# A change to a kernel

A Trainium2 kernel in raw Bass. Each change is traced through the code before it is run; then its result is given, and at the end why.

## The inputs

From the reference program:

~~~python
D_MODEL = 1024
BATCH = 1
SEQ = 512
DEPTH = 1
HEAD_DIM = 64
ATTN_SCALE = HEAD_DIM ** -0.5
QBLK = 128
A_HEADS = 8
A_LATENT = 128
IDX_HEADS = 8
IDX_DIM = 64
IDX_SCALE = (IDX_HEADS * IDX_DIM) ** -0.5
TOPK_MAX = 256
B_HEADS = 4
C_GROUPS = ((128, 1), (512, 4), (2048, 16))
C_HEADS_PER_GROUP = 4
C_HEADS = C_HEADS_PER_GROUP * len(C_GROUPS)
N_BUCKETS = 32
MAX_DISTANCE = 2048
N_BIAS_HEADS = A_HEADS + B_HEADS + C_HEADS
D_FF = -(-8 * D_MODEL // (3 * 256)) * 256
N_BRANCH = 3
IN_SPLITS = (A_HEADS * HEAD_DIM, A_LATENT, IDX_HEADS * IDX_DIM, IDX_DIM, IDX_HEADS,
             B_HEADS * 2 * HEAD_DIM, B_HEADS * 2 * HEAD_DIM, B_HEADS * 2 * HEAD_DIM,
             C_HEADS * HEAD_DIM, C_HEADS * HEAD_DIM, C_HEADS * HEAD_DIM,
             D_MODEL, D_MODEL, D_MODEL)
IN_WIDTH = sum(IN_SPLITS)
EPS = 1e-6
kernel_name = 'hybrid_dsa_diff_dilated_gated_block'
_drawn_inputs = setup_inputs
def setup_inputs(seed: int = 0) -> dict:
    key = jax.random.key(seed)
    ks = jax.random.split(key, 24)
    f32 = jnp.float32
    nrm = lambda k, shape, s: jax.random.normal(k, shape, f32) * s
    gain = lambda k, shape: 1.0 + 0.02 * jax.random.normal(k, shape, f32)
    L, D = DEPTH, D_MODEL
    return {
        'x': nrm(ks[0], (BATCH, SEQ, D), 1.0),
        'c': nrm(ks[1], (BATCH, D), 1.0),
        'w_ada': nrm(ks[2], (L, D, 6 * D), D ** -0.5),
        'b_ada': nrm(ks[3], (L, 6 * D), 0.02),
        'g_norm1': gain(ks[4], (L, D)),
        'w_in': nrm(ks[5], (L, D, IN_WIDTH), D ** -0.5),
        'w_uk': nrm(ks[6], (L, A_HEADS, HEAD_DIM, A_LATENT), HEAD_DIM ** -0.5),
        'w_uv': nrm(ks[7], (L, A_HEADS, A_LATENT, HEAD_DIM), A_LATENT ** -0.5),
        'g_kv': gain(ks[8], (L, A_LATENT)),
        'lam_q1': nrm(ks[9], (L, HEAD_DIM), 0.1),
        'lam_k1': nrm(ks[10], (L, HEAD_DIM), 0.1),
        'lam_q2': nrm(ks[11], (L, HEAD_DIM), 0.1),
        'lam_k2': nrm(ks[12], (L, HEAD_DIM), 0.1),
        'g_subln': gain(ks[13], (L, 2 * HEAD_DIM)),
        'w_branch_a': nrm(ks[14], (L, A_HEADS * HEAD_DIM, D), (A_HEADS * HEAD_DIM) ** -0.5),
        'w_branch_b': nrm(ks[15], (L, B_HEADS * 2 * HEAD_DIM, D), (B_HEADS * 2 * HEAD_DIM) ** -0.5),
        'w_branch_c': nrm(ks[16], (L, C_HEADS_PER_GROUP * HEAD_DIM, D), (C_HEADS_PER_GROUP * HEAD_DIM) ** -0.5),
        'w_out': nrm(ks[17], (L, D, D), D ** -0.5),
        'g_norm2': gain(ks[18], (L, D)),
        'w_gate_up': nrm(ks[19], (L, D, 2 * D_FF), D ** -0.5),
        'w_down': nrm(ks[20], (L, D_FF, D), D_FF ** -0.5),
        'rel_bias': nrm(ks[21], (N_BUCKETS, N_BIAS_HEADS), 0.5),
        'g_final': gain(ks[22], (D,)),
    }
def setup_inputs(seed=0):
    import zlib
    import numpy as np
    out = dict(_drawn_inputs(seed))
    spreads = {}
    factors = {'g_norm1': 4.097,
     'g_kv': 8.0,
     'lam_q1': 22.987,
     'lam_k1': 34.566,
     'lam_k2': 40.128,
     'g_subln': 28.778,
     'g_norm2': 4.641,
     'g_final': 8.138,
     'lam_q2': 8.0}
    for name, (base, spread) in spreads.items():
        noise = np.random.default_rng([zlib.crc32(name.encode()), seed]).standard_normal(out[name].shape)
        drawn = base * np.exp(spread * noise) if base else spread * noise
        out[name] = __import__('jax').numpy.asarray(drawn.astype(out[name].dtype))
    for name, factor in factors.items():
        out[name] = (out[name] * factor).astype(out[name].dtype)
    return out
~~~

## The kernel

This version passes the check below. Parts that the changes do not touch are left out, as marked.

~~~python
from contextlib import ExitStack
import concourse.bass as bass
from concourse import mybir
F32 = mybir.dt.float32
F32R = mybir.dt.float32r
ALU = mybir.AluOpType
ACT = mybir.ActivationFunctionType
P = 128
D = 1024
S = 512
KT = D // P
NBLK = S // P
DH = 64
A_H, B_H, C_H = 8, 4, 4
DFF = 2816
FT = DFF // P
CW = 256
TOPK = 128
ROUNDS = TOPK // 8
EPS = 1e-6
ATTN_SCALE = DH ** -0.5
IDX_SCALE = (8 * 64) ** -0.5
LAM_INIT = 0.8 - 0.6
BIG = 1e30
UNSEEN = -3.0e38
TAKEN = -3.4e38
COL_AQ, COL_AKV, COL_IQ, COL_IKW = 0, 512, 640, 1152
COL_BQ, COL_BK, COL_BV = 1224, 1736, 2248
COL_CQ, COL_CK, COL_CV = 2760, 3528, 4296
COL_Z = 5064
W_AB, W_C0, W_C1 = 640, 384, 256
ROW_AB, ROW_C0, ROW_C1, ROW_C2, ROW_W = 0, 640, 1024, 1280, 1536
CH_A, CH_CQK, CH_CV, CH_BQK, CH_BV, CH_Z, CH_OUT, CH_GU, CH_DN, CH_END = 0, 6, 12, 14, 18, 20, 44, 48, 70, 82
TL_A, TL_CQK, TL_CV, TL_ATT = 0, 14, 26, 34
MIX_C1, MIX_A, MIX_B, N_MIX = 16, 32, 64, 80
N_STEP = 88
STEP_OC = 48
NL_RING, NLB_RING = 4, 7
def transposed_upto(v):
    return min(v - 3 if v < MIX_B else v - 2, N_MIX - 1)
def multiplied_upto(v):
    return min((v - 3 if v < MIX_B else v - 2) - 1, N_MIX - 1)
def transposes_at(v):
    return range(max(transposed_upto(v - 1) + 1, 0), transposed_upto(v) + 1)
def products_at(v):
    return range(max(multiplied_upto(v - 1) + 1, 0), multiplied_upto(v) + 1)
def subs_of(v):
    return [v] if v < MIX_B else [MIX_B + 2 * (v - MIX_B), MIX_B + 2 * (v - MIX_B) + 1]
def mix_of(k):
    return k if k < MIX_B else MIX_B + (k - MIX_B) // 2
def blk_of(v):
    return v // 4 if v < MIX_A else v % 4
def width_of(v):
    if v < MIX_C1:
        return P if v < 4 else 2 * P
    if v < MIX_A:
        return 2 * P
    return P * (v % 4 + 1)
def qlat_at(v):
    return (v - 30) // 4 if 30 <= v < 62 and (v - 30) % 4 == 0 else None
def uv_after(p):
    return (p - 36) // 4 if 36 <= p <= 64 and p % 4 == 0 else None
def ob_at(v):
    return (v - 73) // 4 if 73 <= v <= 85 and (v - 73) % 4 == 0 else None
def dense_at(v):
    if v >= 32:
        return None
    half_ = range(4) if v % 2 == 0 else range(4, 8)
    if v < 16:
        return ("bqk", v // 2), half_
    return ("bv", v // 2 - 8), half_
def chunk_starting_at(v):
    return {0: 14, 4: 15, 8: 16, 12: 17, 16: 18, 24: 19}.get(v)
def attention_tiles():
    names = []
    for v in range(N_STEP):
        if qlat_at(v) is not None:
            names.append(("qlat", qlat_at(v)))
        if v == STEP_OC:
            names += [("oc", 0), ("oc", 1)]
        if dense_at(v) is not None and v % 2 == 0:
            names.append(dense_at(v)[0])
        for p in products_at(v):
            if uv_after(p) is not None:
                names.append(("uv", uv_after(p)))
        if ob_at(v) is not None:
            names.append(("ob", ob_at(v)))
    return {n: TL_ATT + t for t, n in enumerate(names)}
ATT_TILE = attention_tiles()
TL_Z = TL_ATT + len(ATT_TILE)
TL_OUT = TL_Z + 48
TL_GU = TL_OUT + 8
TL_DN = TL_GU + 44
assert TL_Z % 2 == 0
def use(n, i=0, per=0):
    assert per % 2 == 0
    return n % 2, n // 2 + (per // 2) * i
def hybrid_block(nc, a, out):
    ctx = ExitStack()
    def place(name, at_kb, shape, dt=F32):
        return nc.alloc_sbuf_tensor_at(name, shape, dt, offset=16512 + int(at_kb * 1024))
    def sem(name):
        return ctx.enter_context(nc.semaphore(name))
    with ctx:
# ... lines 105 to 113 left out
        R = 84.5
# ... lines 115 to 138 left out
        bqk = place("bqk", R + 69, [P, 8, S])
        bv = place("bv", R + 85, [P, NBLK, 2 * CW])
# ... lines 141 to 184 left out
        def col(n):
            taken[0] += n
            assert taken[0] <= 768
            return cst[:, taken[0] - n:taken[0]]
# ... lines 189 to 201 left out
        def bank(name):
            return ctx.enter_context(nc.psum_tensor(name, [P, S], F32))
# ... lines 204 to 208 left out
        rows_ab = nc.dram_tensor("rows_ab", [A_H + B_H, P, W_AB], F32, kind="Internal").ap()
        rows_c0 = nc.dram_tensor("rows_c0", [C_H, P, W_C0], F32, kind="Internal").ap()
        rows_c1 = nc.dram_tensor("rows_c1", [C_H, P, W_C1], F32, kind="Internal").ap()
        rows_c2 = nc.dram_tensor("rows_c2", [C_H, P, W_C1], F32, kind="Internal").ap()
        far_dram = nc.dram_tensor("far_rows", [S, CW + 8], F32, kind="Internal").ap()
# ... lines 214 to 310 left out
        def wait_tile_made(eng, t, i=0, per=0):
            b, k = use(t, i, per)
            eng.wait_ge(tile_made[b], k + 1)
        def xt_bank(kt):
            return [s_ps[0], s_ps[1], t_ps[0], t_ps[1]][kt % 4]
        def wait_tile_out(eng, t):
            b, k = use(t)
            eng.wait_ge(tile_out[b], k + 1)
        def nl_of(k):
            if k < MIX_B:
                return nl[k % NL_RING], (k - NL_RING if k >= NL_RING else None)
            j = k - MIX_B
            b = (nlb + nl)[j % NLB_RING]
            if j < 3:
                return b, None
            return b, (MIX_B - 7 + j if j < 7 else mix_of(k - NLB_RING))
        def table_of(v):
            w = width_of(v)
            if v < MIX_C1:
                return tab_near[:, v % 4, 2 * P - w:2 * P]
            if v < MIX_A:
                return tab_far[:, v % 4, :]
            return tab[(v // 4) % 2][:, S - w:S]
        w_in = a["w_in"][0]
        def cols(c0, n):
            return w_in[:, c0:c0 + n].rearrange("(k p) n -> p k n", p=P)
        @block.sync
        def _(sp):
            n_loaded = [0, 0]
            def load(n, parts):
                s, k = use(n)
                if k:
                    sp.wait_ge(w_split[s], k)
                for kt, c0, src in parts:
                    sp.dma_start(w_raw[s][:, 0:kt, c0:c0 + src.shape[2]], src).then_inc(w_loaded[s], 16)
                    n_loaded[s] += 1
# ... lines 347 to 376 left out
            sp.dma_start(w_uv[:], a["w_uv"][0].rearrange("h c e -> c h e")).then_inc(wu_in, 16)
            def toeplitz(rows, first, n_rows, w):
                pitch = rows.shape[2]
                dims = [[pitch - 1, P]] + ([[P * pitch, n_rows]] if n_rows > 1 else []) + [[1, w]]
                return bass.AP(tensor=rows.tensor, offset=first * P * pitch + P - 1, ap=dims)
# ... lines 382 to 393 left out
            for n in range(A_H + B_H):
                if n < 2:
                    sp.wait_ge(shifted, MIX_C1)
                elif n - 2 < A_H:
                    sp.wait_ge(shifted, MIX_A + 4 * (n - 1))
                else:
                    sp.wait_ge(shifted, MIX_B + 8 * (n - 1 - A_H))
# ... lines 401 to 407 left out
                def load_z(j, src, kt=KT):
                    s, k = use(CH_Z + j, i, 6)
                    sp.wait_ge(w_split[s], k)
                    if j == 1:
                        sp.sem_inc(z_step, 1)
                        sp.wait_ge(ob_scaled, B_H)
                    sp.dma_start(w_raw[s][:, 0:kt, :], src.rearrange("(k p) n -> p k n", p=P)) \
                        .then_inc(w_loaded[s], 16)
                def load_ada_z(j):
                    if j < 2:
                        sp.wait_ge(mod_made, i + 2)
                    else:
                        sp.wait_ge(ada2_added, 8 * i + 2 * (j - 1))
                    sp.dma_start(ada2[j % 2][:], a["w_ada"][0][2 * j * P:2 * (j + 1) * P, bass.ds(i * D + 2 * D, D)]
                                 .rearrange("(k p) n -> p k n", p=P)).then_inc(ada2_in[j % 2], 16)
# ... lines 423 to 432 left out
            def load_main(n, src):
                s, k = use(n)
                sp.wait_ge(w_split[s], k)
                sp.dma_start(w_raw[s][:, 0:src.shape[0] // P, :], src.rearrange("(k p) n -> p k n", p=P)) \
                    .then_inc(w_loaded[s], 16)
# ... lines 438 to 452 left out
            for b in range(NBLK):
                for half_ in range(2):
                    sp.wait_ge(o_done[half_], b + 1)
                    sp.dma_start(out[0, b * P:(b + 1) * P, half_ * 512:(half_ + 1) * 512],
                                 o_nat[:, b, half_ * 512:(half_ + 1) * 512]).then_inc(stored, 16)
            sp.wait_ge(stored, 16 * 2 * NBLK)
        @block.gpsimd
        def _(pool):
# ... lines 461 to 475 left out
            def power(n, dst, src, w):
                pool.wait_ge(pow_in, n)
                pool.tensor_tensor(dst, src, half[:, 0:w], ALU.pow).then_inc(pow_out, 1)
# ... lines 479 to 481 left out
            def mask_table(v):
                h, i = divmod(v - MIX_A, 4)
                if i == 0:
                    return
                w = width_of(v)
                off = P * i * (i + 1) // 2 - P
                pool.wait_ge(tab_in[h % 2], 16 * (h // 2 + 1))
                pool.wait_ge(mask_ready, 1)
                pool.wait_ge(shifted, max(v - 1, MIX_A))
                pool.tensor_tensor(tm[v % 2][:, 0:w], table_of(v), score[:, off:off + w], ALU.add) \
                    .then_inc(masked, 1)
            for v in range(MIX_A - 1, MIX_B + 16 + 1):
                if MIX_A <= v + 1 < MIX_B:
                    mask_table(v + 1)
                if MIX_A <= v - 1 < MIX_B:
                    pool.wait_ge(recip_made, v - MIX_A)
                    b = nl_of(v - 1)[0][:, 0:width_of(v - 1)]
                    pool.tensor_scalar(b, b, recip[:, v - 1:v], 1.0, ALU.mult, ALU.mult).then_inc(normed, 1)
                if MIX_B <= v - 1 < N_MIX:
                    k = subs_of(v - 1)[1]
                    pool.wait_ge(recip_made, v - MIX_A)
                    b = nl_of(k)[0][:, 0:width_of(v - 1)]
                    pool.tensor_scalar(b, b, recip[:, k:k + 1], 1.0, ALU.mult, ALU.mult).then_inc(normed, 1)
# ... lines 505 to 508 left out
            def add_squares(m, total, src, made):
                pool.wait_ge(made, m + 1)
                n = 2 + 2 * (total + m)
                if m:
                    pool.tensor_tensor(sq_t[:], src, src, ALU.mult).then_inc(pool_seq, 1)
                    pool.wait_ge(pool_seq, n + 1)
                    pool.tensor_tensor(sq_acc[:], sq_acc[:], sq_t[:], ALU.add).then_inc(pool_seq, 1)
                else:
                    pool.tensor_tensor(sq_acc[:], src, src, ALU.mult).then_inc(pool_seq, 2)
                pool.wait_ge(pool_seq, n + 2)
# ... lines 519 to 527 left out
        def _(pe):
            def chunk_ready(n, i=0, per=0):
                s, k = use(n, i, per)
                pe.wait_ge(w_split[s], k + 1)
                return s
            def tile_start(t, i=0, per=0):
                b, k = use(t, i, per)
                if t >= 2:
                    pe.wait_ge(tile_out[b], k)
                return b
            def project(s, t, x_hi, x_lo, kts, m0, mw=P, i=0, per=0, first=True, last=True, ready=None):
                b = tile_start(t, i, per) if first else use(t, i, per)[0]
                for n, (kw, kx) in enumerate(kts):
                    wh, wl = w_hi[s][:, kw, m0:m0 + mw], w_lo[s][:, kw, m0:m0 + mw]
                    start, stop = first and n == 0, last and n == len(kts) - 1
                    if ready is not None:
                        pe.wait_ge(ready, n + 1)
                    pe.matmul(tile_ps[b][0:mw, :], wh, x_hi[:, kx, :], start=start, stop=False)
                    pe.matmul(tile_ps[b][0:mw, :], wh, x_lo[:, kx, :], start=False, stop=False)
                    mm = pe.matmul(tile_ps[b][0:mw, :], wl, x_hi[:, kx, :], start=False, stop=stop)
                if last:
                    mm.then_inc(tile_made[b], 1)
                return mm, b
            straight = [(k, k) for k in range(KT)]
            def project_values(n, t, strided):
                s = chunk_ready(n)
                for r in range(NBLK):
# ... lines 555 to 564 left out
                    mm.then_inc(tile_made[b], 1)
            def project_two(n, t, i=0, per=0, tper=0, mw=(P, P), x=(h_hi, h_lo), kts=straight, ready=None):
                s = chunk_ready(n, i, per)
                for m in range(2):
                    project(s, t + m, *x, kts, m * P, mw[m], i, tper, ready=None if m else ready)
            def mod_columns(sums, n, m0, i=0):
                for m in range(n):
                    mm = pe.matmul(mod_ps[:, bass.ds(m0 + m + 8 * i, 1)], sums[:, m * P:(m + 1) * P], ones[:, 0:1],
                                   start=True, stop=True)
                mm.then_inc(mod_made, 1)
# ... lines 575 to 624 left out
            def near(t, h):
                return cqk[DH * (h % 2):DH * (h % 2) + DH, t + h // 2, :]
            def scores(k):
                v = mix_of(k)
                w, i = width_of(v), blk_of(v)
                if k >= 2:
                    pe.wait_ge(shifted, k - 1)
                ps = s_ps[k % 2]
                if v < MIX_C1:
                    h = v % 4
                    mm = pe.matmul(ps[:, 0:w], near(0, h)[:, i * P:(i + 1) * P],
                                   near(6, h)[:, (i + 1) * P - w:(i + 1) * P], start=True, stop=True)
                elif v < MIX_A:
                    h, r = v % 4, (v - MIX_C1) // 4
                    for g in range(2):
                        mm = pe.matmul(ps[:, g * P:(g + 1) * P],
                                       near(2 + 2 * g, h).rearrange("p (t r) -> p r t", r=4)[:, r, :],
                                       near(8 + 2 * g, h).rearrange("p (t r) -> p r t", r=4)[:, r, :],
                                       start=True, stop=True)
                elif v < MIX_B:
                    h = (v - MIX_A) // 4
                    if i == 0:
                        wait_tile_out(pe, ATT_TILE["qlat", h])
                    mm = pe.matmul(ps[:, 0:w], qlat[h % 2][:, i * P:(i + 1) * P], kv_T[:, 0:w], start=True, stop=True)
                else:
                    h, m = (v - MIX_B) // 4, k % 2
                    mm = pe.matmul(ps[:, 0:w], bqk[DH * m:DH * m + DH, h, i * P:(i + 1) * P],
                                   bqk[DH * m:DH * m + DH, 4 + h, 0:w], start=True, stop=True)
                mm.then_inc(scores_made, 1)
            def transpose_probs(v):
                if v < MIX_A:
                    pe.wait_ge(exped, v + 1)
                elif v < MIX_B:
                    pe.wait_ge(normed, v - MIX_A + 1)
                else:
                    pe.wait_ge(mixed, v - MIX_B + 1)
                if v >= 2:
                    pe.wait_ge(pt_ready, v - 1)
                src = nl_of(subs_of(v)[0])[0]
                for j in range(width_of(v) // P):
                    mm = pe.transpose(t_ps[v % 2][:, j * P:(j + 1) * P], src[:, j * P:(j + 1) * P], ident[:])
                mm.then_inc(transposed, 1)
            def times_values(v):
                pe.wait_ge(pt_ready, v + 1)
                g = v // 4
                if v % 4 == 0 and g >= 2:
                    if v < MIX_A + 8:
                        pe.wait_ge(o_read[g % 2], g // 2)
                    elif v < MIX_B + 8:
                        pe.wait_ge(olat_in, g - 2 - MIX_A // 4 + 1)
                    else:
                        pe.wait_ge(ob_scaled, g - 2 - MIX_B // 4 + 1)
                o, p_t, nj = o_ps[g % 2], pt[v % 2], width_of(v) // P
                for j in range(nj):
                    p_j, flags = p_t[:, j * P:(j + 1) * P], dict(start=j == 0, stop=j == nj - 1)
                    if v < MIX_C1:
                        h, i = v % 4, v // 4
                        mm = pe.matmul(o[:, h * DH:(h + 1) * DH], p_j, cv[:, i + 1 - nj + j, h * DH:(h + 1) * DH],
                                       **flags)
                    elif v < MIX_A:
                        h, r = v % 4, (v - MIX_C1) // 4
                        c0 = CW * (1 + j) + h * DH
                        mm = pe.matmul(o[:, h * DH:(h + 1) * DH], p_j, cv[:, r, c0:c0 + DH], **flags)
                    elif v < MIX_B:
                        i = v % 4
                        mm = pe.matmul(o[:, i * P:(i + 1) * P], kv_nat[:, j, :], p_j, **flags)
                    else:
                        h, i = (v - MIX_B) // 4, v % 4
                        mm = pe.matmul(o[:, i * P:(i + 1) * P], p_j, bv[:, j, h * P:(h + 1) * P], **flags)
                if v % 4 == 3:
                    mm.then_inc(o_made[g % 2], 1)
                else:
                    mm.then_inc(pt_used, 1)
            def latent_queries(h):
                b = tile_start(ATT_TILE["qlat", h])
                if h == 0:
                    pe.wait_ge(wu_in, 32)
                d0 = DH * (h % 2)
                pe.matmul(tile_ps[b][:], w_uk[d0:d0 + DH, h // 2, :], aq_T[d0:d0 + DH, h // 2, :],
                          start=True, stop=True).then_inc(tile_made[b], 1)
            def up_values(h):
                b = tile_start(ATT_TILE["uv", h])
                pe.wait_ge(olat_in, h + 1)
                pe.matmul(tile_ps[b][0:DH, :], w_uv[:, h, :], olat[:], start=True, stop=True) \
                    .then_inc(tile_made[b], 1)
            def transpose_c(t):
                b = tile_start(ATT_TILE["oc", t])
                pe.wait_ge(oc_mixed, NBLK)
                for r in range(NBLK):
                    mm = pe.transpose(tile_ps[b][:, r * P:(r + 1) * P], o_near[:, r, t * P:(t + 1) * P], ident[:])
                mm.then_inc(tile_made[b], 1)
            def transpose_b(h):
                b = tile_start(ATT_TILE["ob", h])
                pe.wait_ge(ob_scaled, h + 1)
                for r in range(NBLK):
                    mm = pe.transpose(tile_ps[b][:, r * P:(r + 1) * P], olat[:, r * P:(r + 1) * P], ident[:])
                mm.then_inc(tile_made[b], 1)
            def project_b(v):
                if chunk_starting_at(v) is not None:
                    chunk_ready(chunk_starting_at(v))
                (kind, n), kts = dense_at(v)
                t = ATT_TILE[kind, n]
                if kind == "bqk":
                    project((CH_BQK + n // 2) % 2, t, h_hi, h_lo, [(k, k) for k in kts], n % 2 * P,
                            first=v % 2 == 0, last=v % 2 == 1)
                    return
                s, r = (CH_BV + n // 4) % 2, n % 4
                b = tile_start(t) if v % 2 == 0 else t % 2
                for kt in kts:
                    hh, hl = h_hi[:, kt, r * P:(r + 1) * P], h_lo[:, kt, r * P:(r + 1) * P]
                    pe.matmul(tile_ps[b][:, 0:CW], hh, w_hi[s][:, kt, :], start=kt == 0, stop=False)
                    pe.matmul(tile_ps[b][:, 0:CW], hh, w_lo[s][:, kt, :], start=False, stop=False)
                    mm = pe.matmul(tile_ps[b][:, 0:CW], hl, w_hi[s][:, kt, :], start=False, stop=kt == KT - 1)
                if v % 2 == 1:
                    mm.then_inc(tile_made[b], 1)
            for t in (TL_ATT - 2, TL_ATT - 1):
                wait_tile_out(pe, t)
            pe.wait_ge(idx_relu, 24)
            pe.wait_ge(kv_ready, 1)
            for v in range(N_STEP):
                if qlat_at(v) is not None:
                    latent_queries(qlat_at(v))
                if v == STEP_OC:
                    transpose_c(0)
                    transpose_c(1)
                if v == MIX_B:
                    for n in (6, 7):
                        wait_tile_out(pe, ATT_TILE["bv", n])
                if v < N_MIX:
                    for k in subs_of(v):
                        scores(k)
                if dense_at(v) is not None:
                    project_b(v)
                for t in transposes_at(v):
                    transpose_probs(t)
                for p in products_at(v):
                    times_values(p)
                    if uv_after(p) is not None:
                        up_values(uv_after(p))
                if ob_at(v) is not None:
                    transpose_b(ob_at(v))
            wait_tile_out(pe, TL_Z - 2)
            wait_tile_out(pe, TL_Z - 1)
            with pe.Fori(0, 4) as i:
                four, two = straight[0:4], straight[0:2]
                project_two(CH_Z + 0, TL_Z + 0, i, 6, 12)
                project_two(CH_Z + 1, TL_Z + 2, i, 6, 12, x=(oa_hi, oa_lo), kts=four)
                project_two(CH_Z + 2, TL_Z + 4, i, 6, 12)
                project_two(CH_Z + 3, TL_Z + 6, i, 6, 12, x=(ob_hi, ob_lo), kts=four)
                project_two(CH_Z + 4, TL_Z + 8, i, 6, 12)
                pe.wait_ge(ada2_added, 8 * i + 8)
                mod_columns(ada2_sum, 8, 16, i)
                project_two(CH_Z + 5, TL_Z + 10, i, 6, 12, x=(oc_hi, oc_lo), kts=two)
            for m in range(KT):
                if m % 2 == 0:
# ... lines 780 to 788 left out
            def sum_squares(n):
                pe.wait_ge(squared, n)
                for r in range(NBLK):
                    mm = pe.matmul(t_ps[0][:, r:r + 1], sq_acc[:, r * P:(r + 1) * P], ones[:, 0:1],
                                   start=True, stop=True)
                mm.then_inc(ssq_made, 1)
# ... lines 795 to 813 left out
            for b in range(NBLK):
                for half_ in range(2):
# ... lines 816 to 819 left out
                    if n >= 4:
                        pe.wait_ge(o_done[half_], b - 1)
                    for j in range(4):
                        mm = pe.transpose(ps[:, j * P:(j + 1) * P],
# ... lines 824 to 826 left out
        def _(act):
            def make_hi(n, t_before, i=0, per=0, tper=0, used=None, kt=KT):
                s, k = use(n, i, per)
                act.wait_ge(w_loaded[s], (k + 1) * 16 + (16 if s == 0 and n >= 2 else 0))
                if used is not None:
                    act.wait_ge(dn_used, used)
                elif t_before is not None:
                    wait_tile_made(act, t_before, i, tper)
                nc.scalar.activation(w_hi[s][:, 0:kt, :], w_raw[s][:, 0:kt, :], ACT.Copy).then_inc(w_hi_made[s], 1)
            def evacuate(t, dst, scale=1.0, i=0, per=0, width=S, parts=P):
                wait_tile_made(act, t, i, per)
                b = t % 2
                nc.scalar.activation(dst, tile_ps[b][0:parts, 0:width], ACT.Copy, scale=scale) \
                    .then_inc(tile_out[b], 1)
# ... lines 841 to 902 left out
            with act.Fori(0, 3) as i:
                for j, scale in enumerate((-ATTN_SCALE, 1.0)):
                    make_hi(CH_CQK + j + 1, TL_CQK + 2 * j - 1, i, 2, 4)
                    for m in range(2):
                        evacuate(TL_CQK + 2 * j + m, cqk[:, bass.ds(i * 2 + 6 * j + m, 1), :], scale, i, 4)
            make_hi(13, TL_CV - 1)
            for r in range(NBLK):
                evacuate(TL_CV + r, cv[:, r, CW:2 * CW], width=CW)
            make_hi(14, TL_CV + 3)
            for r in range(NBLK):
                evacuate(TL_CV + 4 + r, cv[:, r, 2 * CW:3 * CW], width=CW)
            def exponentials(k):
                act.wait_ge(shifted, k + 1)
                b = nl_of(k)[0][:, 0:width_of(mix_of(k))]
                act.activation(b, b, ACT.Exp, bias=negmax[:, k:k + 1], scale=-1.0,
                               accum_out=expsum[:, k:k + 1]).then_inc(exped, 1)
            def copy_transposed(v):
                w = width_of(v)
                act.wait_ge(transposed, v + 1)
                if v >= 2:
                    u = v - 2
                    if u % 4 == 3:
                        act.wait_ge(o_made[u // 4 % 2], u // 4 // 2 + 1)
                    else:
                        act.wait_ge(pt_used, u + 1 - (u + 1) // 4)
                act.activation(pt[v % 2][:, 0:w], t_ps[v % 2][:, 0:w], ACT.Copy).then_inc(pt_ready, 1)
            def split_hi(name, dst, parts=P, scale=1.0):
                t = ATT_TILE[name]
                wait_tile_made(act, t)
                act.activation(dst, tile_ps[t % 2][0:parts, :], ACT.Copy, scale=scale).then_inc(att_hi, 1)
            for v in range(N_STEP):
                if v < N_MIX:
                    for k in subs_of(v):
                        exponentials(k)
                if v and dense_at(v - 1) is not None and v % 2 == 0:
                    (kind, n), _ = dense_at(v - 1)
                    if kind == "bqk":
                        evacuate(ATT_TILE["bqk", n], bqk[:, n // 2 // 2 * 2 + n // 2 % 2 * 4 + n % 2, :],
                                 1.0 if n // 2 % 2 else -ATTN_SCALE)
                    else:
                        evacuate(ATT_TILE["bv", n], bv[:, n % 4, n // 4 * CW:(n // 4 + 1) * CW], width=CW)
                if v and chunk_starting_at(v - 1) is not None and v < 24:
                    n = chunk_starting_at(v - 1)
                    make_hi(n + 1, TL_CV + 7 if v == 1 else ATT_TILE[dense_at(v - 2)[0]])
                if qlat_at(v) is not None:
                    h = qlat_at(v)
                    evacuate(ATT_TILE["qlat", h], qlat[h % 2][:])
                if v == 42:
                    act.wait_ge(c_dif_made, 1)
                    act.activation(c_exp2, c_dif, ACT.Exp).then_inc(c_exped, 1)
                for t in transposes_at(v):
                    copy_transposed(t)
                for p in products_at(v):
                    if MIX_A <= p < MIX_B and p % 4 == 3:
                        g = p // 4
                        act.wait_ge(o_made[g % 2], g // 2 + 1)
                        if p > MIX_A + 3:
                            wait_tile_made(act, ATT_TILE["uv", (p - MIX_A) // 4 - 1])
                        act.activation(olat[:], o_ps[g % 2][:], ACT.Copy).then_inc(olat_in, 1)
                    if MIX_B <= p and p % 4 == 3:
                        g, h = p // 4, (p - MIX_B) // 4
                        act.wait_ge(o_made[g % 2], g // 2 + 1)
# ... lines 965 to 969 left out
                                .then_inc(ob_sq, 1)
                for p in products_at(v - 1):
                    if uv_after(p) is not None:
                        h = uv_after(p)
                        d0 = DH * (h % 2)
                        split_hi(("uv", h), oa_hi[d0:d0 + DH, h // 2, :], DH)
                if v == STEP_OC:
                    split_hi(("oc", 0), oc_hi[:, 0, :])
                    split_hi(("oc", 1), oc_hi[:, 1, :])
                if ob_at(v) is not None:
                    split_hi(("ob", ob_at(v)), ob_hi[:, ob_at(v), :], scale=g_sub_s)
                if v == N_MIX - 1:
                    make_hi(20, ATT_TILE["bv", 7])
            with act.Fori(0, 4) as i:
                def gates(j, dst, after):
                    for m in range(2):
                        b, k = use(TL_Z + after + m, i, 12)
                        act.wait_ge(tile_out[b], k + 1)
                        t = TL_Z + 2 * j + m
                        wait_tile_made(act, t, i, 12)
                        act.activation(dst[:, m, :], tile_ps[t % 2][:], ACT.Sigmoid).then_inc(tile_out[t % 2], 1)
                make_hi(CH_Z + 1, TL_Z - 1, i, 6, 12, kt=4)
                gates(0, sig_a, -2)
                make_hi(CH_Z + 2, TL_Z + 1, i, 6, 12)
                make_hi(CH_Z + 3, TL_Z + 3, i, 6, 12, kt=4)
                gates(2, sig_b, -6)
                make_hi(CH_Z + 4, TL_Z + 5, i, 6, 12)
                make_hi(CH_Z + 5, TL_Z + 7, i, 6, 12, kt=2)
                gates(4, sig_a, 2)
                make_hi(CH_Z + 6, TL_Z + 9, i, 6, 12)
                for m in range(2):
                    act.wait_ge(merged, 2 * i + m + 1)
                    act.activation(mg_hi[:, bass.ds(2 * i + m, 1), :], mg[:, m, :], ACT.Copy).then_inc(mg_hi_made, 1)
            act.wait_ge(mod2_ready, 1)
            for m in range(KT):
                if m % 2 == 0:
                    make_hi(CH_OUT + m // 2 + 1, TL_OUT + m - 1)
                if m >= 2:
                    act.wait_ge(x1_made, m - 1)
# ... lines 1009 to 1048 left out
        def _(dve):
            steps = [0]
            def link(ins):
                steps[0] += 1
                ins.then_inc(dve_seq, 1)
                dve.wait_ge(dve_seq, steps[0])
            def make_lo(n, i=0, per=0, kt=KT):
                s, k = use(n, i, per)
                dve.wait_ge(w_hi_made[s], k + 1)
                dve.tensor_tensor(w_lo[s][:, 0:kt, :], w_raw[s][:, 0:kt, :], w_hi[s][:, 0:kt, :].bitcast(F32),
                                  ALU.subtract) \
                    .then_inc(w_split[s], 1)
# ... lines 1061 to 1133 left out
            def select_keys(group, done, n_ops, i=0, per=0):
                n = done
                before = {}
                for _ in range(4):
                    for blk in group:
                        c0, w = blocks[blk]
                        if blk in before:
                            dve.wait_ge(topk_seq, before[blk] + per * i)
                            if per:
                                dve.sem_inc(topk_step, 1)
# ... lines 1144 to 1146 left out
                    for blk in group:
                        c0, w = blocks[blk]
                        dve.wait_ge(topk_seq, before[blk] + per * i)
                        if per:
                            dve.sem_inc(topk_step, 1)
# ... lines 1152 to 1168 left out
            def shift(k):
                v = mix_of(k)
                w = width_of(v)
                dve.wait_ge(scores_made, k + 1)
                if k == 0:
                    dve.wait_ge(tab_near_in, 16)
                if k == MIX_C1:
                    dve.wait_ge(tab_far_in, 32)
                table = table_of(v)
                if MIX_A <= v < MIX_B:
                    h, i = divmod(v - MIX_A, 4)
                    if i:
                        dve.wait_ge(masked, 3 * h + i)
                        table = tm[v % 2][:, 0:w]
                    else:
                        dve.wait_ge(tab_in[h % 2], 16 * (h // 2 + 1))
                elif v >= MIX_B and v % 4 == 0:
                    h = (v - MIX_B) // 4 + A_H
                    dve.wait_ge(tab_in[h % 2], 16 * (h // 2 + 1))
                b, before = nl_of(k)
                if before is not None:
                    dve.wait_ge(transposed, before + 1)
                dve.tensor_tensor_reduce(out=b[:, 0:w], in0=s_ps[k % 2][:, 0:w], in1=table, scale=1.0, scalar=3e38,
                                         op0=ALU.add, op1=ALU.min, accum_out=negmax[:, k:k + 1]) \
                    .then_inc(shifted, 1)
            def split_lo(n, name, dst, hi, parts=P, scale=None):
                t = ATT_TILE[name]
                dve.wait_ge(att_hi, n + 1)
                src = tile_ps[t % 2][0:parts, :]
                if scale is None:
                    dve.tensor_tensor(dst, src, hi.bitcast(F32), ALU.subtract).then_inc(tile_out[t % 2], 1)
                else:
                    dve.scalar_tensor_tensor(out=dst, in0=src, scalar=scale, in1=hi.bitcast(F32), op0=ALU.mult,
                                             op1=ALU.subtract).then_inc(tile_out[t % 2], 1)
            n_split = 0
            for v in range(N_STEP):
                if v < N_MIX:
                    shift(subs_of(v)[0])
                if v and chunk_starting_at(v - 1) is not None and v < 24:
                    make_lo(chunk_starting_at(v - 1) + 1)
                if MIX_A <= v - 1 < MIX_B:
                    dve.wait_ge(exped, v)
                    dve.reciprocal(recip[:, v - 1:v], expsum[:, v - 1:v]).then_inc(recip_made, 1)
                if MIX_B <= v - 1 < N_MIX:
                    k0, k1 = subs_of(v - 1)
                    dve.wait_ge(exped, k1 + 1)
                    link(dve.reciprocal(recip[:, k0:k1 + 1], expsum[:, k0:k1 + 1]))
                    dve.tensor_tensor(recip[:, k1:k1 + 1], recip[:, k1:k1 + 1], neg_lam, ALU.mult) \
                        .then_inc(recip_made, 1)
                if MIX_B <= v < N_MIX:
                    shift(subs_of(v)[1])
                if MIX_B <= v - 1 < N_MIX:
                    k0, k1 = subs_of(v - 1)
                    w = width_of(v - 1)
                    dve.wait_ge(normed, v - MIX_A)
                    b0, b1 = nl_of(k0)[0][:, 0:w], nl_of(k1)[0][:, 0:w]
                    dve.scalar_tensor_tensor(out=b0, in0=b0, scalar=recip[:, k0:k0 + 1], in1=b1, op0=ALU.mult,
                                             op1=ALU.add).then_inc(mixed, 1)
                for p in products_at(v):
                    if p < MIX_A and p % 4 == 3:
                        g = p // 4
                        dve.wait_ge(o_made[g % 2], g // 2 + 1)
                        dst = o_near[:, g, :] if g < 4 else o_far[:, g - 4, 0:CW]
                        dve.tensor_copy(dst, o_ps[g % 2][:, 0:CW]).then_inc(o_read[g % 2], 1)
                        if g == 7:
                            dve.wait_ge(exped, MIX_A)
                            dve.tensor_copy(o_far[:, :, CW:CW + 4],
                                            negmax[:, 16:32].rearrange("p (r h) -> p r h", h=4))
# ... lines 1237 to 1239 left out
                def by_head(x):
                    return x.rearrange("p (b h) -> p b h", h=4)
# ... lines 1242 to 1272 left out
                if v >= 72 and (v - 72) % 4 == 0 and h < B_H:
                    g = MIX_B // 4 + h
                    dve.wait_ge(pow_out, 3 + h)
                    if h == 0:
                        wait_tile_made(dve, ATT_TILE["uv", A_H - 1])
                    else:
                        wait_tile_made(dve, ATT_TILE["ob", h - 1])
                    for i in range(NBLK):
                        ins = dve.tensor_scalar(olat[:, i * P:(i + 1) * P], o_ps[g % 2][:, i * P:(i + 1) * P],
# ... lines 1282 to 1301 left out
                def product(t, dst, gate):
                    wait_tile_made(dve, TL_Z + t, i, 12)
                    dve.tensor_tensor(dst, tile_ps[t % 2][:], gate, ALU.mult).then_inc(tile_out[t % 2], 1)
                def gate_ready(t):
                    b, k = use(TL_Z + t, i, 12)
                    dve.wait_ge(tile_out[b], k + 1)
# ... lines 1308 to 1361 left out
            def mean_square(n):
                dve.wait_ge(ssq_made, n)
                dve.tensor_scalar(ms_n, t_ps[0][:, 0:4], 1.0 / D, EPS, ALU.mult, ALU.add).then_inc(pow_in, 1)
# ... lines 1365 to 1392 left out
            for m in range(4):
# ... lines 1394 to 1396 left out
                for half_ in range(2):
                    t = 2 * m + half_
                    wait_tile_out(dve, TL_DN + t)
                    dve.tensor_tensor(x1[:, t, :], x1[:, t, :], yd_t[half_][:], ALU.add).then_inc(x2_made, 1)
            mean_square(2)
            dve.wait_ge(pow_out, 8)
# ... lines 1403 to 1406 left out
_INS = ["x", "c", "w_ada", "b_ada", "g_norm1", "w_in", "w_uk", "w_uv", "g_kv", "lam_q1", "lam_k1", "lam_q2", "lam_k2",
# ... lines 1408 to 1412 left out
    def bucket(dist):
        n = np.maximum(dist, 0)
        nf = np.maximum(n, 1).astype(np.float32)
        large = 16 + (np.log(nf / np.float32(16)) / np.float32(math.log(2048 / 16)) * np.float32(16)).astype(np.int32)
        return np.where(n < 16, n, np.minimum(large, 31))
    hot = np.zeros((33, ROW_W), np.float32)
    def fill(c0, dist, seen, step=1):
        for j, (d, ok) in enumerate(zip(dist, seen)):
            hot[bucket(d * step) if ok else 32, c0 + j] = -1.0 if ok else BIG
# ... lines 1422 to 1429 left out
def kernel(**inputs):
# ... lines 1431 to 1436 left out
    for name in _INS + ["bucket_onehot"]:
        x = bias_onehot() if name == "bucket_onehot" else _np.ascontiguousarray(inputs[name])
        arrays[f"in_{name}_dram"] = x
        args[name] = nc.dram_tensor(f"in_{name}_dram", x.shape, _mybir.dt.from_np(x.dtype), kind="ExternalInput").ap()
    out = nc.dram_tensor("out_0_dram", (1, S, D), F32, kind="ExternalOutput").ap()
# ... lines 1442 to 1445 left out
~~~

## The check

Each version is built for the chip and then run in the instruction-level simulator with its race detector on. The run must end, and the outputs must be finite and agree with the reference within bounds. A version can fail by a data race, a semaphore race, a deadlock, NaN or inf, wrong values, a read of memory that it has not written, or a refusal by the build. The simulator fills memory that was never written with NaN and refuses most reads of bytes that still belong to an earlier tile.

## Change 1, to the kernel above

~~~diff
--- before.py
+++ after.py
@@ -34,7 +34,7 @@
 TL_A, TL_CQK, TL_CV, TL_ATT = 0, 14, 26, 34
 MIX_C1, MIX_A, MIX_B, N_MIX = 16, 32, 64, 80
 N_STEP = 88
-STEP_OC = 48
+STEP_OC = 49
 NL_RING, NLB_RING = 4, 7
 def transposed_upto(v):
     return min(v - 3 if v < MIX_B else v - 2, N_MIX - 1)
@@ -63,26 +63,29 @@
 def ob_at(v):
     return (v - 73) // 4 if 73 <= v <= 85 and (v - 73) % 4 == 0 else None
 def dense_at(v):
-    if v >= 32:
-        return None
-    half_ = range(4) if v % 2 == 0 else range(4, 8)
-    if v < 16:
-        return ("bqk", v // 2), half_
-    return ("bv", v // 2 - 8), half_
+    if v < MIX_A:
+        return ("bqk", v // 4), range(2 * (v % 4), 2 * (v % 4) + 2)
+    n, part = divmod(v - MIX_A - 2, 4)
+    if 0 <= n < 8 and part < 3:
+        return ("bv", n), (range(0, 3), range(3, 6), range(6, 8))[part]
+    return None
+def dense_ending_at(v):
+    d = dense_at(v)
+    return d[0] if d is not None and KT - 1 in d[1] else None
 def chunk_starting_at(v):
-    return {0: 14, 4: 15, 8: 16, 12: 17, 16: 18, 24: 19}.get(v)
+    return {0: 14, 8: 15, 16: 16, 24: 17, MIX_A + 2: 18, MIX_A + 18: 19}.get(v)
 def attention_tiles():
     names = []
     for v in range(N_STEP):
         if qlat_at(v) is not None:
             names.append(("qlat", qlat_at(v)))
-        if v == STEP_OC:
-            names += [("oc", 0), ("oc", 1)]
-        if dense_at(v) is not None and v % 2 == 0:
+        if dense_at(v) is not None and 0 in dense_at(v)[1]:
             names.append(dense_at(v)[0])
         for p in products_at(v):
             if uv_after(p) is not None:
                 names.append(("uv", uv_after(p)))
+        if v == STEP_OC:
+            names += [("oc", 0), ("oc", 1)]
         if ob_at(v) is not None:
             names.append(("ob", ob_at(v)))
     return {n: TL_ATT + t for t, n in enumerate(names)}
@@ -665,6 +668,9 @@
                     mm = pe.transpose(t_ps[v % 2][:, j * P:(j + 1) * P], src[:, j * P:(j + 1) * P], ident[:])
                 mm.then_inc(transposed, 1)
             def times_values(v):
+                if v == MIX_B:
+                    wait_tile_out(pe, ATT_TILE["bv", 6])
+                    wait_tile_out(pe, ATT_TILE["bv", 7])
                 pe.wait_ge(pt_ready, v + 1)
                 g = v // 4
                 if v % 4 == 0 and g >= 2:
@@ -726,16 +732,16 @@
                 t = ATT_TILE[kind, n]
                 if kind == "bqk":
                     project((CH_BQK + n // 2) % 2, t, h_hi, h_lo, [(k, k) for k in kts], n % 2 * P,
-                            first=v % 2 == 0, last=v % 2 == 1)
+                            first=0 in kts, last=KT - 1 in kts)
                     return
                 s, r = (CH_BV + n // 4) % 2, n % 4
-                b = tile_start(t) if v % 2 == 0 else t % 2
+                b = tile_start(t) if 0 in kts else t % 2
                 for kt in kts:
                     hh, hl = h_hi[:, kt, r * P:(r + 1) * P], h_lo[:, kt, r * P:(r + 1) * P]
                     pe.matmul(tile_ps[b][:, 0:CW], hh, w_hi[s][:, kt, :], start=kt == 0, stop=False)
                     pe.matmul(tile_ps[b][:, 0:CW], hh, w_lo[s][:, kt, :], start=False, stop=False)
                     mm = pe.matmul(tile_ps[b][:, 0:CW], hl, w_hi[s][:, kt, :], start=False, stop=kt == KT - 1)
-                if v % 2 == 1:
+                if KT - 1 in kts:
                     mm.then_inc(tile_made[b], 1)
             for t in (TL_ATT - 2, TL_ATT - 1):
                 wait_tile_out(pe, t)
@@ -744,12 +750,9 @@
             for v in range(N_STEP):
                 if qlat_at(v) is not None:
                     latent_queries(qlat_at(v))
-                if v == STEP_OC:
-                    transpose_c(0)
-                    transpose_c(1)
                 if v == MIX_B:
-                    for n in (6, 7):
-                        wait_tile_out(pe, ATT_TILE["bv", n])
+                    wait_tile_out(pe, ATT_TILE["bqk", 6])
+                    wait_tile_out(pe, ATT_TILE["bqk", 7])
                 if v < N_MIX:
                     for k in subs_of(v):
                         scores(k)
@@ -761,6 +764,9 @@
                     times_values(p)
                     if uv_after(p) is not None:
                         up_values(uv_after(p))
+                if v == STEP_OC:
+                    transpose_c(0)
+                    transpose_c(1)
                 if ob_at(v) is not None:
                     transpose_b(ob_at(v))
             wait_tile_out(pe, TL_Z - 2)
@@ -934,16 +940,17 @@
                 if v < N_MIX:
                     for k in subs_of(v):
                         exponentials(k)
-                if v and dense_at(v - 1) is not None and v % 2 == 0:
-                    (kind, n), _ = dense_at(v - 1)
+                if v and dense_ending_at(v - 1) is not None:
+                    kind, n = dense_ending_at(v - 1)
                     if kind == "bqk":
                         evacuate(ATT_TILE["bqk", n], bqk[:, n // 2 // 2 * 2 + n // 2 % 2 * 4 + n % 2, :],
                                  1.0 if n // 2 % 2 else -ATTN_SCALE)
                     else:
                         evacuate(ATT_TILE["bv", n], bv[:, n % 4, n // 4 * CW:(n // 4 + 1) * CW], width=CW)
-                if v and chunk_starting_at(v - 1) is not None and v < 24:
+                if v and chunk_starting_at(v - 1) in range(14, 19):
                     n = chunk_starting_at(v - 1)
-                    make_hi(n + 1, TL_CV + 7 if v == 1 else ATT_TILE[dense_at(v - 2)[0]])
+                    before = {14: TL_CV + 7, 18: ATT_TILE["bqk", 7]}
+                    make_hi(n + 1, before[n] if n in before else ATT_TILE[dense_at(v - 2)[0]])
                 if qlat_at(v) is not None:
                     h = qlat_at(v)
                     evacuate(ATT_TILE["qlat", h], qlat[h % 2][:])
@@ -979,7 +986,7 @@
                 if ob_at(v) is not None:
                     split_hi(("ob", ob_at(v)), ob_hi[:, ob_at(v), :], scale=g_sub_s)
                 if v == N_MIX - 1:
-                    make_hi(20, ATT_TILE["bv", 7])
+                    make_hi(20, ATT_TILE["bv", 3])
             with act.Fori(0, 4) as i:
                 def gates(j, dst, after):
                     for m in range(2):
@@ -1204,7 +1211,7 @@
             for v in range(N_STEP):
                 if v < N_MIX:
                     shift(subs_of(v)[0])
-                if v and chunk_starting_at(v - 1) is not None and v < 24:
+                if v and chunk_starting_at(v - 1) in range(14, 19):
                     make_lo(chunk_starting_at(v - 1) + 1)
                 if MIX_A <= v - 1 < MIX_B:
                     dve.wait_ge(exped, v)
~~~

### Trace

1. Hunks in order.
- `STEP_OC` goes 48 → 49.
- `dense_at` spreads bqk tiles over four steps each (v 0..31) and bv tiles over three each (v 34..64). `dense_ending_at` is new. `chunk_starting_at` becomes 0, 8, 16, 24, 34, 50 for chunks 14..19.
- `attention_tiles` appends dense tiles when kt 0 is included, and oc after uv.
- `times_values(64)` waits for bv 6 and 7.
- `project_b` takes first and last from `kts`.
- The PE loop waits for bqk 6, 7 at v = 64 and moves `transpose_c` after the products.
- ACT evacuates on `dense_ending_at`; `make_hi` has a new `before` table; `make_hi(20)` waits for bv 3.
- The DVE `make_lo` condition becomes `in range(14, 19)`.

2. Numbering by hand, TL_ATT = 34. bqk0..7 = 34..41. At v=30 qlat0 = 42. Then qlat1 43, bv0 44, qlat2 45, bv1 46, uv0 47 (p=36 at v=40), qlat3 48, bv2 49, uv1 50, qlat4 51, bv3 52, uv2 53 (v=48), oc0 54, oc1 55 (v=49), qlat5 56, bv4 57, uv3 58, qlat6 59, bv5 60, uv4 61, qlat7 62, bv6 63, uv5 64, bv7 65, uv6 66 (p=60 at v=64), uv7 67 (p=64 at v=67), ob0..3 = 68..71. That is 38 tiles, so TL_Z = 72, even.

3. Does PE issue in that order? Each step runs qlat, scores, dense, transposes, products with uv, oc, ob. The list has qlat, dense, uv, oc, ob. They agree.

4. Can another tile enter a bank whose accumulation is open? bqk7 (41, bank 1) runs v 28..31, and qlat0 at v=30 is 42, bank 0. bv1 ends at v=40 in `project_b`, before uv0 is issued in the products; bv2 at 44, bv7 at 64 likewise. oc at 49 lies between bv3 (46..48) and bv4 (50..52). Only bqk7/qlat0 interleave, in different banks. The PSUM page's rule that `first_mm` clears its own bank's bits therefore does no harm.

5. Flags. For v=0, `kts` = 0,1: first true, `start` on kt 0. v=1: first false, bank from `use(t)[0]`. v=3: `kts` = 6,7, last true, stop and `tile_made`. bv: 0..2, 3..5, 6..7; start at kt 0, stop at kt 7, increment when 7 is in `kts`. Each tile increments once and all eight kt are covered.

6. Weights. bqk n uses chunk 14 + n//2: starts at v = 0, 8, 16, 24. bv n uses 18 + n//4: bv0 at 34, bv4 at 50. `make_hi` on ACT runs 15 at v=1, 16 at 9, 17 at 17, 18 at 25, 19 at 35. What does each overwrite? 16 overwrites chunk 14, last used by bqk1; `dense_at(7)` is bqk1. 17: `dense_at(15)` = bqk3. 18: `dense_at(23)` = bqk5. 19 overwrites 17, last tile bqk7, named by the table. 20 overwrites 18 (slot 0), last tile bv3, waited for by `make_hi(20, ATT_TILE["bv", 3])`. `make_lo` waits for `w_hi_made`, hence comes later still. Chunk 21 waits for tile TL_Z - 1. All overwrites close.

7. Can the sync queue now stall? Load n waits for the split of n-2: chunk 18's load needs v=9, 19's needs DVE v=17, 20's needs v=25. The tables `tab_in` are first needed at v=32, which is later. However `shift(16)` waits `tab_far_in` ≥ 32. Were the far table load behind chunk 19's load in the queue, DVE would block at v=16 before the split at v=17. The order of those loads is in the left-out lines after `toeplitz`, so this stays open. Under an order that loads the tables first it does not arise.

8. Does `tile_start` ever wait for an evacuation that cannot come? Same-bank predecessors:
- qlat1 (43) needs 41, evacuated at ACT v=32. bv0 (44) needs 42, ACT 30.
- bv1 (46, v=38) needs bv0: ends 36, ACT 37.
- qlat3 (48, v=42) needs bv1, ACT 41. bv2 (49) needs uv0's `split_lo`, after ACT v=41.
- qlat4 (51, v=46) needs bv2, ACT 45. uv2 (53, v=48) needs qlat4, ACT 46.
- oc0 (54, v=49) needs bv3 (52): ends 48, evacuated early in ACT v=49 after `exponentials(49)`, whose scores PE issued earlier in v=49.
- oc1 (55) needs uv2's low split. ACT v=49 splits uv2 (`products_at(48)` is p=44) ahead of oc, so its high half precedes.
- qlat5 (56, v=50) needs oc0, bv4 (57) needs oc1.
- qlat6 needs bv4 (ACT 53), qlat7 at 58 needs bv5 (ACT 57), bv7 at 62 needs bv6 (ACT 61), uv7 at 67 needs bv7 (ACT 65).

9. The tight link is uv2 then oc. ACT `att_hi` order changes: formerly oc at 48 and then uv2 at 49, now uv2, oc0, oc1 at 49. DVE must take low halves in the same order within v=49. If it took oc first, `split_lo` would count the wrong increment; if it took uv2 only at v=50, `shift(50)` would need scores that PE issues after oc1. The DVE call sites are left out. The tile list and ACT both now place uv ahead of oc in one step, but nothing printed settles the DVE side.

10. Who else reads with a moved wait? `scores` from v=64 reads bqk; bqk6 (bank 0) and bqk7 (bank 1) are waited for, and the counters cover earlier ones. `times_values(64)` runs at v=67. bv6 (63) and bv7 (65) are both in bank 1, so bank 0 needs another closure: bv5 = 60 is the last bank 0 bv tile, and PE already waited for it at qlat7's `tile_start` (62 needs `tile_out[0]` ≥ 31, which includes tile 60). Bank 1's count 33 covers bv2, 4, 6 and 7. All bv bytes are therefore written before the first read.

11. Could ACT block? `make_hi(19)` at v=35 needs chunk 19 loaded, whose split prerequisite is v=17. `make_lo` at DVE v=35 comes after `shift(35)`, which feeds `exponentials(35)` on ACT before `make_hi`. No cycle. bqk7's evacuation at ACT v=32 needs PE v=31; fine. `None in range(14, 19)` is false, as intended.

12. Does any hold reach into shared bytes? bqk and bv are written later than before and read at the same time as before. w_raw, w_hi and w_lo for chunks 18 and 19 stay live longer, to v=64. Whether some buffer shares those bytes in that period is in the left-out placements. `oc_mixed` is only waited for later than before.

13. Oc timing at v=49: transposes do 46, products 45, needing `pt_ready` 46 from ACT v=48. The wait `normed` ≥ 15 comes from pool's v=47. Nothing there needs a later step.

14. Weighing: no printed line gives a fault. The riskiest access is oc1 entering bank 1 behind uv2, closed on the printed side by ACT's uv split preceding its oc split and by `tile_start(55)`. The residual risks are the DVE split order, the table load order and the aliasing, all unseen. Forecast: it passes, a deadlock being the next likeliest.

Verdict before the run: it passes the check (chance of passing: 77 in 100).

### Result

The version passed the check.

## Why change 1 passed

A near version deadlocked:

~~~text
DeadlockException: Deadlock detected!
simulate(): machine quiescent with 9 timeline(s) still parked — deadlock:
  Core 0: PE waits for ACT, ACT waits for DVE, DVE waits for PE.
  The program has branches, so an instruction said to be still to come may never run.
  Core 0: PE is stuck at I-2332 (EventSemaphore, just before kernel.py:720): tile_out0 (Sem108) is 26 and must be >= 27. ACT I-4742 (Activation, kernel.py:845) would add 1, but comes 1 instruction after I-4740, where ACT is stuck; 25 more instructions would add to it.
[cut]
~~~

From that version to this one:

~~~diff
--- before.py
+++ after.py
@@ -80,6 +80,4 @@
         if qlat_at(v) is not None:
             names.append(("qlat", qlat_at(v)))
-        if v == STEP_OC:
-            names += [("oc", 0), ("oc", 1)]
         if dense_at(v) is not None and 0 in dense_at(v)[1]:
             names.append(dense_at(v)[0])
@@ -87,4 +85,6 @@
             if uv_after(p) is not None:
                 names.append(("uv", uv_after(p)))
+        if v == STEP_OC:
+            names += [("oc", 0), ("oc", 1)]
         if ob_at(v) is not None:
             names.append(("ob", ob_at(v)))
@@ -751,7 +751,4 @@
                 if qlat_at(v) is not None:
                     latent_queries(qlat_at(v))
-                if v == STEP_OC:
-                    transpose_c(0)
-                    transpose_c(1)
                 if v == MIX_B:
                     wait_tile_out(pe, ATT_TILE["bqk", 6])
@@ -768,4 +765,7 @@
                     if uv_after(p) is not None:
                         up_values(uv_after(p))
+                if v == STEP_OC:
+                    transpose_c(0)
+                    transpose_c(1)
                 if ob_at(v) is not None:
                     transpose_b(ob_at(v))
~~~

The tight place is oc0 at v = 49. Under the new schedule it is tile 54, so `tile_start` waits for `tile_out[0]` ≥ 27, the release of tile 52, which is bv3. PE ends bv3 at v = 48. ACT evacuates it at v = 49, after `exponentials(49)`. That waits for `shift(49)` on DVE, which waits for `scores(49)` on PE. So `scores(49)` must be issued before `transpose_c(0)`; placing `transpose_c` after the products, later in the same step, does this.

The near version called `transpose_c(0)` at the top of the step. Its message fits exactly: `tile_out0` "is 26 and must be >= 27", with PE waiting for ACT, ACT for DVE and DVE for PE. The stuck ACT instruction is likely `exponentials(49)` or its wait, since the message does not name the source line of I-4740. The move in `attention_tiles` changes no number, because no qlat, dense or uv tile starts at v = 49.

The kernel before the change also transposed at the top, at v = 48, but there oc0 and oc1 followed uv1 and qlat4, which ACT handles at v = 45 and 46, before `exponentials(48)`. The deciding rule comes from the code: each engine's stream order and these waits. The message confirms it.

On a chip. No chip run of this version is shown, and a pass in the simulator leaves that open.

The trace in hindsight. The forecast was right. Step 8 decided it: "evacuated early in ACT v=49 after `exponentials(49)`, whose scores PE issued earlier in v=49" is the exact link whose reversal deadlocked the near version. No step that the verdict rests on proved to be false. Step 12 overstates one span: only chunk 19's `w_hi` and `w_lo` are read until v = 64, while chunk 18's are last read by bv3 at v = 48, and `w_raw` is read only until the splits at v = 25 and 35. Step 14 ranked oc1 behind uv2 as the riskiest access, while the near run stopped first at oc0 behind bv3. Steps 7, 9 and 12 left the order of table loads, the DVE split order and shared bytes to left-out lines; the pass settles these for the simulator only.

To carry over. When work is spread over later steps so that a PSUM tile's predecessor changes, find which step releases that predecessor on the evacuating engine, and check that the producing engine has already issued everything the evacuator needs earlier in that step.
